# A change to a kernel

A Trainium2 kernel in raw Bass. Each change is traced through the code before it is run; then its result is given, and at the end why.

## The inputs

From the reference program:

~~~python
D_MODEL = 1024
BATCH = 1
SEQ = 512
DEPTH = 1
PLE_DIM = 256
MIX_WIDTH = D_MODEL
ATTN_WIDTH = MIX_WIDTH // 2
SGU_WIDTH = MIX_WIDTH - ATTN_WIDTH
HEAD_DIM = 64
N_ATTN_HEADS = ATTN_WIDTH // HEAD_DIM
N_SGU_GROUPS = 4
SGU_GROUP_DIM = SGU_WIDTH // N_SGU_GROUPS
SGU_CHUNK = 128
DILATION_PAIRS = ((128, 1), (512, 4), (2048, 16))
QBLK = 128
D_FF = ((8 * D_MODEL + 3 * 256 - 1) // (3 * 256)) * 256
PROJ_COLS = 3 * ATTN_WIDTH + 2 * SGU_WIDTH
EPS = 1e-6
NEG = -1e30
DEPTH_2 = 2
N_MIXERS = 2
N_A_LAYERS = (DEPTH_2 + 1) // 2
N_B_LAYERS = DEPTH_2 // 2
Q_BLOCK = 128
SB_HEADS = 16
SB_HEAD_DIM = D_MODEL // SB_HEADS
DSA_HEADS = 16
DSA_LATENT = 128
DSA_V_DIM = D_MODEL // DSA_HEADS
IDX_HEADS = 8
IDX_DIM = 64
TOPK_MAX = 256
DSA_IN = DSA_HEADS * DSA_LATENT + DSA_LATENT + IDX_HEADS * IDX_DIM + IDX_DIM + IDX_HEADS
NUM_BUCKETS = 32
MAX_DISTANCE = 128
FFN_DIM = 2816
CONV_W = 3
RMS_EPS = 1e-6
NEG_2 = -1e30
_drawn_inputs = setup_inputs
def setup_inputs(seed=0):
    out = dict(first_inputs(seed))
    for name, value in second_inputs(seed + 1).items():
        if name != "x":
            out[name + "_2"] = value
    return out
def setup_inputs(seed=0):
    import zlib
    import numpy as np
    out = dict(_drawn_inputs(seed))
    spreads = {}
    factors = {'sgu_ln_g': 3.478,
     'sgu_ln_b': 6.822,
     'b_pe_gate': 8.0,
     'ada_b_2': 6.372,
     'norm_mix_2': 6.356,
     'norm_ffn_2': 4.896,
     'dsa_q_norm_2': 8.0,
     'dsa_k_norm_2': 8.0,
     'rel_bias_2': 5.067,
     'ffn_conv_b_2': 8.0}
    for name, (base, spread) in spreads.items():
        noise = np.random.default_rng([zlib.crc32(name.encode()), seed]).standard_normal(out[name].shape)
        drawn = base * np.exp(spread * noise) if base else spread * noise
        out[name] = __import__('jax').numpy.asarray(drawn.astype(out[name].dtype))
    for name, factor in factors.items():
        out[name] = (out[name] * factor).astype(out[name].dtype)
    return out
~~~

## The kernel

This version passes the check below. Parts that the changes do not touch are left out, as marked.

~~~python
from contextlib import ExitStack
import math
import numpy as np
import concourse.bass as bass
from concourse import mybir
F32 = mybir.dt.float32
F32R = mybir.dt.float32r
BF16 = mybir.dt.bfloat16
U32 = mybir.dt.uint32
ACT = mybir.ActivationFunctionType
ALU = mybir.AluOpType
P = 128
S = 512
D = 1024
DC = D // P
TT = S // P
ATT = 512
A_HEADS, A_HD = 8, 64
GROUPS = 4
# ... lines 20 to 24 left out
IDX_HEADS, IDX_DIM = 8, 64
# ... lines 26 to 34 left out
MOD = 6 * DC
SPAN = 640
ADA_STEP = 12
# ... lines 38 to 80 left out
    before = 0
# ... lines 82 to 97 left out
def two_blocks(nc, x_in, p_in, vecs_in, stream_in, ada_in, consts_in, bias_in, onehot_in, rel_in,
# ... lines 99 to 104 left out
    with ctx:
# ... lines 106 to 111 left out
        big = sb("big", [P, 24, S])
        tmp = sb("tmp", [P, 4, S])
        with ExitStack() as first:
            y = sb("y", [P, DC, S], F32, first)
            bias = sb("bias", [P, DC, S], F32, first)
# ... lines 117 to 132 left out
        mods = sb("mods", [P, 2 * MOD])
# ... lines 134 to 137 left out
        neg_max = sb("neg_max", [P, n_stat])
        den = sb("den", [P, n_stat])
        rden = sb("rden", [P, n_stat])
# ... lines 141 to 145 left out
        with ExitStack() as first:
            sgu_g = sb("sgu_g", [P, P], F32, first)
            sgu_b = sb("sgu_b", [P, P], F32, first)
            bs = sb("bs", [P, GROUPS, P], F32, first)
            ws = sb("ws", [P, GROUPS, P], F32, first)
# ... lines 151 to 153 left out
        with ExitStack() as first:
            cond = sb("cond", [P, D], F32, first)
# ... lines 156 to 159 left out
            lat_lo = sb("lat_lo", [P, S], F32R, second)
            ctx.push(second.pop_all())
        bank = [ctx.enter_context(nc.psum_tensor(f"bank{i}", [P, S], F32)) for i in range(6)]
# ... lines 163 to 168 stand in the diff
        neg_suffix = consts[:, 3, :]
        upper = consts[:, 4, :]
        causal = consts[:, 5, :]
# ... lines 172 to 176 left out
        def mod(layer, which, c):
            return mods[:, layer * MOD + which * DC + c:layer * MOD + which * DC + c + 1]
# ... lines 179 to 184 left out
        block_done = sem("block_done")
# ... lines 186 to 197 left out
        rms_ready, inverse_step, rstd_ready = sem("rms_ready"), sem("inverse_step"), sem("rstd_ready")
# ... lines 199 to 203 left out
        mixed_ready, mixed_step, sgu_ready = sem("mixed_ready"), sem("mixed_step"), sem("sgu_ready")
        post_step = sem("post_step")
        silu_ready, conv_base, conv_step, hidden_ready = sem("silu_ready"), sem("conv_base"), sem("conv_step"), sem("hidden_ready")
        cond_ready, ada_done, ada_copied, mods_ready = sem("cond_ready"), sem("ada_done"), sem("ada_copied"), sem("mods_ready")
        ada_landed = [sem(f"ada_landed{j}") for j in range(4)]
# ... lines 209 to 219 left out
        def freed(name, n):
            eng, before = FREED[name]
            if eng == "x":
                return x_ready, X_AT[name] + n
            return banks_free[eng], 4 + before[eng] + n
# ... lines 225 to 232 left out
        def pe_begin(pe, name):
            before = FREED[name][1]
            pe.wait_ge(banks_free["act"], 4 + before["act"])
            pe.wait_ge(banks_free["dve"], 4 + before["dve"])
# ... lines 237 to 252 left out
        def pe_tile_pair(pe, name, j, chunks, high, low, start=True, stop=True, after=None):
            tiles = [(bank[j + n], (START[name] + j + n) % SPLIT) for n in range(2)]
            for n in range(2):
                pe.wait_ge(split_ready, START[name] + 1 + j + n)
                pe.wait_ge(*freed(name, j + n - 3))
            for k in chunks:
# ... lines 259 to 264 left out
                for o, s in tiles:
                    last = stop and k == chunks[-1]
                    m = pe.matmul(o[:], w_hi[:, s, cols], a_lo[:, k, :], start=False, stop=last, skip_group_check=True)
                    if last:
                        m.then_inc(block_done, 1)
                if after is not None:
                    after(k)
        def pe_tiles(pe, name, split=None, norm=None):
# ... lines 273 to 275 left out
            if split == "attn":
                for j in (0, 2):
                    pe_tile_pair(pe, name, j, range(4, 8), lambda k: (hi_ready, SPLIT_AT["sgu"] + k - 3), lambda k: low_done("sgu", k - 4), stop=False)
# ... lines 279 to 283 left out
            elif split == "pre_ffn":
                pe_tile_pair(pe, name, 0, range(DC), lambda k: (hi_ready, SPLIT_AT[split] + k + 1), lambda k: low_done(split, k),
                             after=lambda k: k and pe_sum_group(pe, split, k - 1))
                pe_sum_group(pe, split, DC - 1)
                pe_tile(pe, name, 2, 2)
                pe_spread(pe, split)
                pe_tile(pe, name, 3, 3)
                done = 4
            elif split is not None:
                pe_tile_pair(pe, name, 0, range(B_EARLY + 1 if split == "battn" else 0, DC), lambda k: (hi_ready, SPLIT_AT[split] + k + 1), lambda k: low_done(split, k),
                             start=split != "battn")
# ... lines 295 to 297 left out
            if (n - done) // 4 > 1:
                with pe.Fori(done // 4, n // 4) as r:
                    for j in range(4):
                        pe_tile(pe, name, j, r * 4 + j)
# ... lines 302 to 309 stand in the diff
                    s = (START[name] + i) % SPLIT
                    first = name == "z" and b == 0
                    pe.wait_ge(*((half_ready, 1) if first else (split_ready, START[name] + i + 1)))
                    for t, k2 in ([(t, k2) for k2 in range(2) for t in range(TT)] if first else
# ... lines 314 to 319 stand in the diff
                        hi, lo = w_hi[:, s, k2 * S:(k2 + 1) * S], w_lo[:, s, k2 * S:(k2 + 1) * S]
                        xh, xl = a_hi[:, k, t * P:(t + 1) * P], a_lo[:, k, t * P:(t + 1) * P]
# ... lines 322 to 328 stand in the diff
        def sum_columns(name):
            return (bank[0] if name in ("post_ffn", "mix1") else bank[4])[:, 0:TT]
        def pe_sum_group(pe, name, g):
# ... lines 332 to 340 left out
        def pe_spread_rows(pe):
            for t in range(TT):
                m = pe.matmul(rstd_bank[:, t * P:(t + 1) * P], rms[:, 1, t:t + 1].broadcast_to([P, P]), ident, start=True, stop=True)
            return m
        def pe_spread(pe, name):
            pe.wait_ge(inverse_step, 5 * inverse_index(name) + 5)
            pe_spread_rows(pe).then_inc(rstd_ready, 1)
        def pe_norm(pe, name, first=0):
            for g in range(first, len(NORM_GROUPS[name])):
                pe_sum_group(pe, name, g)
            pe_spread(pe, name)
        def pe_down(pe, name, n, norm=None):
            def chunk(j, i, start=False):
# ... lines 354 to 357 left out
                for c in (4, 5, 6, 7, 0, 1, 2, 3) if start else range(DC):
                    if start and c == 0:
                        pe_begin(pe, {"down1": "pe_proj", "down2": "qi", "down3": "end"}[name])
                    m = pe_three_passes(pe, bank[c][:], w_hi[:, s, c * P:(c + 1) * P], w_lo[:, s, c * P:(c + 1) * P],
                                        hi, lo, start, False, skip_group_check=True)
                    if c == (3 if start else DC - 1):
                        m.then_inc(block_done, 1)
# ... lines 365 to 373 left out
            for c in range(DC):
                for i in last:
# ... lines 376 to 378 left out
                    if c == DC - 1:
                        m.then_inc(block_done, 1)
                if c < DC - 1:
                    m.then_inc(down_done, 1)
                if norm and c in (3, 5, 7):
# ... lines 384 to 390 stand in the diff
        d_sems, d_units = attention("d", D_HEADS)
        index_rows = squares[IDX_DIM:IDX_DIM + IDX_HEADS, 1, :]
        lat_sums = bank[7][:, 0:TT]
# ... lines 394 to 396 left out
        def q_tokens(g, t):
            return big[:, 4 * (g + 1) + t, :] if g < 3 else probs_t[:, t, :]
        def index_buf(n):
# ... lines 400 to 433 stand in the diff
            h, i = units[u]
            pe.wait_ge(sems["copied"], u + 1)
            if h >= 4 and i == 0:
                pe.wait_ge(sems["evac"], h // 2 - 1)
            for j in range(i + 1):
                for side in range(2):
                    o = out_bank(h)[64 * side:64 * side + 64, i * P:(i + 1) * P]
                    m = pe.matmul(o, big[:, 8 + j, (h - 1 + side) * A_HD:(h + side) * A_HD], y[:, (u - 1 + side) % 4, j * P:(j + 1) * P],
# ... lines 442 to 491 stand in the diff
                if step < n:
                    h, i = units[step]
                    cols = P * (i + 1)
                    if step >= 3:
                        pe.wait_ge(sems["masked"], step - 2)
# ... lines 497 to 500 left out
                    masked = mask is not None and i
                    m = pe.matmul(b[:, 0:cols], queries(h, i), keys(h, cols), start=True, stop=not masked)
                    if masked:
                        m = pe.matmul(b[:, 0:cols], ident_b[:], mask(i, cols), start=False, stop=True)
                    m.then_inc(sems["scores"], 1)
                if 3 <= step < n + 3:
                    u = step - 3
                    h, i = units[u]
                    pe.wait_ge(sems["normed"], u + 1)
                    if u >= 2:
                        pe.wait_ge(sems["copied"], u - 1)
                    for j in range(i + 1):
                        m = pe.transpose(bank[(3, 5)[u % 2]][:, j * P:(j + 1) * P], tmp[:, u % 4, j * P:(j + 1) * P], ident)
                    m.then_inc(sems["turned"], 1)
                if step >= 4 and step % 2:
                    u = step - 4
                    h, i = units[u]
                    pe.wait_ge(sems["copied"], u + 1)
# ... lines 519 to 526 left out
        def dve_attention(v, sems, units, tables, base, low=None, scaled=False):
            for step in range(len(units) + 5):
                if low is not None and step >= 5 and units[step - 5][0] % 2 and units[step - 5][1] == TT - 1:
                    low(v, units[step - 5][0] // 2)
                if step < len(units):
# ... lines 532 to 534 left out
                    v.wait_ge(sems["scaled" if scaled else "scores"], u + 1)
                    if u >= 4 and not scaled:
                        v.wait_ge(sems["turned"], u - 3)
                    v.tensor_tensor_reduce(tmp[:, u % 4, 0:cols], (tmp[:, u % 4, :] if scaled else bank[u % 3])[:, 0:cols], tables(h, cols),
                                           -1.0, 3e38, ALU.add, ALU.min, neg_max[:, base + u:base + u + 1]).then_inc(sems["masked"], 1)
# ... lines 540 to 543 left out
                    v.wait_ge(sems["exp"], u + 1)
                    v.reciprocal(rden[:, base + u:base + u + 1], den[:, base + u:base + u + 1]).then_inc(sems["rden"], 1)
                    v.wait_ge(sems["rden"], u + 1)
                    v.tensor_scalar(tmp[:, u % 4, 0:cols], tmp[:, u % 4, 0:cols], rden[:, base + u:base + u + 1], None,
                                    ALU.mult).then_inc(sems["normed"], 1)
        def act_attention(a, sems, units, probs, base, evacuate, scale=None):
            late = scale is not None
            for step in range(len(units) + 3 + late):
# ... lines 552 to 555 left out
                    a.wait_ge(sems["scores"], u + 1)
                    if u >= 4:
                        a.wait_ge(sems["turned"], u - 3)
                    a.activation(tmp[:, u % 4, 0:cols], bank[u % 3][:, 0:cols], ACT.Copy, scale=scale(h, i)).then_inc(sems["scaled"], 1)
                if late <= step < len(units) + late:
# ... lines 561 to 563 left out
                    a.wait_ge(sems["masked"], u + 1)
                    a.activation(tmp[:, u % 4, 0:cols], tmp[:, u % 4, 0:cols], ACT.Exp, bias=neg_max[:, base + u:base + u + 1],
                                 scale=-1.0, accum_out=den[:, base + u:base + u + 1]).then_inc(sems["exp"], 1)
# ... lines 567 to 570 left out
                    a.wait_ge(sems["turned"], u + 1)
                    if u >= 4:
                        a.wait_ge(sems["out"], u - 3)
                    a.activation(probs(u)[:, 0:cols], bank[(3, 5)[u % 2]][:, 0:cols], ACT.Copy).then_inc(sems["copied"], 1)
# ... lines 575 to 581 left out
            sem(f"b_{k}") for k in ("scores", "neg_abs", "exp", "ln", "softplus", "high", "low", "logits", "weights", "out", "evac"))
# ... lines 583 to 606 left out
        def pe_stick(pe):
# ... lines 608 to 634 left out
            def suffixes(c):
                for u in range(B_UNITS):
                    pe.wait_ge(b_lo, B_UNITS * c + max(u + 1, 3))
                    for side in range(2):
                        for j in range(TT):
# ... lines 640 to 642 left out
                            for j2 in range(j, TT):
                                u2, at2 = b_place(side, j2)
                                w = S - P * j2
                                first = at + P * (j2 - j)
# ... lines 647 to 778 left out
        def inverse_index(name):
            return NORM_INDEX[name] + 5 * (name == "ffn1")
        def act_rms(a, name):
            a.wait_ge(inverse_step, 5 * inverse_index(name) + 1)
            a.activation(rms[:, 0, :], inverse_steps(name)[:, 1, :], ACT.Sqrt).then_inc(rms_ready, 1)
# ... lines 784 to 798 left out
        def dve_diag(v, name, add=True, wait=True):
            s = NORM_INDEX[name]
            if add:
                dve_add_squares(v, name)
            v.wait_ge(group_used, GROUP_AT[name] + len(NORM_GROUPS[name]))
            dve_inverse(v, inverse_steps(name), rms, sum_columns(name), P * NORM_CHUNKS[name], (rms_ready, s + 1), inverse_index(name))
            if wait:
                v.wait_ge(rstd_ready, s + 1)
        def dve_add_square(v, name, c):
            g, place, added = square_place(name, c)
            if place:
                v.wait_ge(sq_ready, SQUARE_AT[name] + c + 1)
                if place > 1:
                    v.wait_ge(sq_added, added)
                group = square_sum[:, (GROUP_AT[name] + g) % 2, :]
                v.tensor_tensor(group, group, square_buf(name, added), ALU.add).then_inc(sq_added, 1)
# ... lines 815 to 826 left out
        def write_low(e, sem_done, split, c, shift=None, first=0):
# ... lines 828 to 833 left out
        def dve_scale_split(v, name, split, chunks, srcs, gain, shift=None, first=0):
# ... lines 835 to 912 left out
        def _(pool):
            def split(j, s, b, turn, wait=True, pieces=1):
# ... lines 915 to 967 left out
            for g in range(3):
# ... lines 969 to 971 left out
                pool.wait_ge(inverse_step, 5 * (10 + g) + 5)
# ... lines 973 to 980 left out
        def _(pe):
# ... lines 982 to 984 left out
            pe_token_tiles(pe, "z", split="pre_mix")
# ... lines 986 to 992 left out
            m.then_inc(rel_row, 1)
            pe_tiles(pe, "u")
            pe_tiles(pe, "q")
# ... lines 996 to 1014 stand in the diff
                pe_sum_group(pe, "attn", g)
            pe_tiles(pe, "out1", "attn", norm="post_mix")
# ... lines 1017 to 1022 left out
            pe.wait_ge(inverse_step, 5 * NORM_INDEX["post_ffn"] + 1)
            pe_begin(pe, "pe_proj")
            pe.wait_ge(*low_done("p", 1))
            for b in range(2):
                s = (START["pe_proj"] + b) % SPLIT
                pe.wait_ge(split_ready, START["pe_proj"] + b + 1)
                for t in range(4):
                    pe.wait_ge(*freed("pe_proj", 4 * b + t - 3))
# ... lines 1031 to 1034 left out
                    m.then_inc(*((pe_ready, 1) if t < 3 else (block_done, 1)))
# ... lines 1036 to 1048 left out
            def index_scores(n):
                i, h = 1 + n // IDX_HEADS, n % IDX_HEADS
                cols = P * (i + 1)
                if n == 0:
                    pe.wait_ge(*freed("ki", 1))
# ... lines 1054 to 1138 left out
        def ada_load(a, n, m):
            a.dma_start(y_flat[:, m * D:(m + 1) * D], ada_in[bass.ds(n, 1)].rearrange("o p k -> (o p) k")).then_inc(ada_landed[m], 16)
        def act_conv(a, layer):
            phase = "gu2" if layer == 0 else "gu3"
            a.preload_act_table(ACT.Silu)
            def turn(r, split=False):
                for jj in range(2):
                    a.wait_ge(hidden_ready, layer * FC + jj + 1 + 2 * r)
                    for g in range(2):
# ... lines 1148 to 1150 left out
                        a.activation(tmp[:, n, :], bank[n][:], ACT.Identity, bias=vecs[:, bass.ds(r * 16 + (col + 3), 1)],
                                     scale=vecs[:, bass.ds(r * 16 + (col + 2), 1)]).then_inc(conv_base, 1)
# ... lines 1153 to 1165 left out
        def act_stream_squares(a, name, n, tile_ready, done):
            for c in range(DC):
# ... lines 1168 to 1170 left out
                a.activation(y[:, c, :], b, ACT.Copy).then_inc(done, 1)
        @block.scalar
        def _(a):
# ... lines 1174 to 1178 left out
            for c in range(DC + 1):
                if c < DC:
                    a.wait_ge(x_landed[c * X_PARTS // DC], 16)
                    a.activation(a_hi[:, c, :], x[:, c, :], ACT.Copy, scale=vec("ln_pre_mix", c)).then_inc(hi_ready, 1)
# ... lines 1183 to 1191 left out
            a.dma_start(ws[:], ws_in).then_inc(rows_landed, 16)
            a.dma_start(cond[:], c_in.partition_broadcast(P)).then_inc(cond_landed, 16)
            a.dma_start(bias[:], bias_in).then_inc(bias_landed, 16)
            a.dma_start(big[:, 22:24, :], p_in).then_inc(p_landed, 16)
            a.preload_act_table(ACT.Gelu_apprx_tanh)
            a.wait_ge(first_kept, 1)
            for t in range(TT):
                act_tile(a, "z", t, START["z"] + 3, big[:, 16 + t, :], ACT.Gelu_apprx_tanh, scale=first_rstd[:, t:t + 1])
            a.wait_ge(rstd_ready, NORM_INDEX["pre_mix"] + 1)
            a.activation(first_rows[:], rstd_bank[:], ACT.Copy).then_inc(first_spread, 1)
            a.wait_ge(rel_row, 1)
            for n in range(2):
                a.activation(y_flat[0:D_HEADS, n * (SPAN // 2):(n + 1) * (SPAN // 2)], bank[6 + n][0:D_HEADS, 0:SPAN // 2],
                             ACT.Copy).then_inc(rel_copied, 1)
            a.wait_ge(rel_copied, 2)
            a.dma_start(scratch, y_flat[0:D_HEADS, 0:SPAN]).then_inc(rel_stored, 16)
            for c in range(4):
                a.wait_ge(*freed("u", c + 1))
                a.activation(big[:, 12 + c, :], big[:, 12 + c, :], ACT.Gelu_apprx_tanh).then_inc(gated, 1)
                if c == 0:
                    a.wait_ge(z_step, 33)
# ... lines 1213 to 1228 stand in the diff
            act_rms(a, "attn")
            act_high(a, "attn", 4)
            act_stream_squares(a, "post_mix", 4, lambda c: a.wait_ge(block_done, START["out1"] + c + 1), banks_free["act"])
            act_rms(a, "post_mix")
            for c in range(DC + 1):
                if c < DC:
                    a.wait_ge(*x_done("post_mix", c))
                    a.activation(a_hi[:, c, :], x[:, c, :], ACT.Copy, scale=vec("ln_pre_ffn", c)).then_inc(hi_ready, 1)
                if c:
                    act_square(a, "pre_ffn", c - 1, x[:, c - 1, :])
            act_rms(a, "pre_ffn")
            a.preload_act_table(ACT.Silu)
            a.wait_ge(rstd_ready, NORM_INDEX["pre_ffn"] + 1)
            a.activation(gate_rstd, rstd_bank[:], ACT.Copy).then_inc(rstd_kept, 1)
            def silu_tile(jj, scaled, loads):
                for n in loads:
                    a.wait_ge(ada_done, n[0] - 3)
                    ada_load(a, *n)
                a.wait_ge(banks_free["dve"], scaled)
# ... lines 1248 to 1260 left out
            for k in range(2):
                a.activation(a_hi[:, 6 + k, :], big[:, 22 + k, :], ACT.Copy).then_inc(hi_ready, 1)
            a.wait_ge(ada_done, 2 * MOD)
            act_stream_squares(a, "post_ffn", 8, lambda c: wait_down(a, 0, c), down_taken)
            act_rms(a, "post_ffn")
            def projected(c):
                if c % 4 < 3:
                    a.wait_ge(pe_ready, 3 * (c // 4) + c % 4 + 1)
                else:
                    a.wait_ge(block_done, START["pe_proj"] + c // 4 + 1)
                a.activation(big[:, c, :], bank[c % 4][:], ACT.Copy).then_inc(banks_free["act"], 1)
# ... lines 1272 to 1330 left out
            def token_squares(g, t):
# ... lines 1332 to 1334 left out
                for h in range(4):
                    n = 4 * TT * g + 4 * t + h
                    m = a.activation(tmp[:, t % 2, h * P:(h + 1) * P], q_tokens(g, t)[:, h * P:(h + 1) * P], ACT.Square,
                                     accum_out=q_sums[:, n:n + 1])
# ... lines 1339 to 1351 left out
            a.activation(wi[:].rearrange("p t h -> p (t h)"), bank[4][:, 0:TT * IDX_HEADS], ACT.Copy,
                         scale=IDX_HEADS ** -0.5).then_inc(wi_taken, 1)
# ... lines 1354 to 1384 left out
            for h in range(2):
                if h:
                    q_root(3)
                    a.preload_act_table(ACT.Exp)
                for t in range(TT):
                    if h == 0 or t < 3:
                        a.wait_ge(uv_ready, 4 * h + t + 1)
                    else:
                        a.wait_ge(block_done, START["uv"] + 1)
                    a.activation(big[:, 16 + 2 * t + h, :], bank[t][:], ACT.Copy).then_inc(banks_free["act"], 1)
            def d_evacuate(a, c):
                a.activation(a_hi[:, c, :], bank[6 + c % 2][:], ACT.Copy).then_inc(hi_ready, 1)
            place_queries(3, range(2))
            act_attention(a, d_sems, d_units, lambda u: probs_t[:, u % 4, :], n_stat // 2, d_evacuate)
            act_x_squares(a, "ffn1", "out3")
            act_rms(a, "ffn1")
# ... lines 1401 to 1409 stand in the diff
        def dve_conv(v, layer):
            phase = "gu2" if layer == 0 else "gu3"
            def turn(r, split=False):
                for jj in range(2):
                    for g in range(2):
# ... lines 1415 to 1417 left out
                        v.scalar_tensor_tensor(tmp[:, n, 1:S], bank[n][:, 0:S - 1], vecs[:, bass.ds(r * 16 + (col + 1), 1)],
                                               tmp[:, n, 1:S], ALU.mult, ALU.add).then_inc(conv_step, 1)
                        v.wait_ge(conv_step, layer * 2 * FC + n + 1 + 4 * r)
                        v.scalar_tensor_tensor(tmp[:, n, 2:S], bank[n][:, 0:S - 2], vecs[:, bass.ds(r * 16 + col, 1)],
                                               tmp[:, n, 2:S], ALU.mult, ALU.add).then_inc(banks_free["dve"], 1)
                    counter, value = freed(phase, 2 * jj + 2)
                    v.wait_ge(counter, value + 4 * r)
                    v.wait_ge(silu_ready, FC + layer * FC + jj + 1 + 2 * r)
                    v.tensor_tensor(big[:, bass.ds(r * 2 + jj, 1), :].rearrange("p o s -> p (o s)"), tmp[:, 2 * jj, :],
                                    tmp[:, 2 * jj + 1, :], ALU.mult).then_inc(hidden_ready, 1)
                    if split and jj == 0:
# ... lines 1429 to 1431 left out
            turn(FC // 2 - 1, split=True)
        def dve_residual(v, update, layer, which, ready, n, norm=None):
            slow = n == 4
            for c in range(DC):
# ... lines 1436 to 1438 left out
                v.scalar_tensor_tensor(x[:, c, :], bank[c % n][:], mod(layer, which, c), x[:, c, :], ALU.mult,
                                       ALU.add).then_inc(x_ready, 1)
# ... lines 1441 to 1445 left out
        def _(v):
# ... lines 1447 to 1455 left out
            dve_diag(v, "pre_mix", add=False, wait=False)
# ... lines 1457 to 1459 left out
            def scaled_tile(name, c, dst, factor):
                v.wait_ge(block_done, START[name] + c + 1)
                v.scalar_tensor_tensor(dst, bank[c][:], factor, first_rows[:], ALU.mult, ALU.mult).then_inc(banks_free["dve"], 1)
            def gate_tile(c):
                scaled_tile("u", c, big[:, 12 + c, :], 1.0)
            def query_tile(c):
                scaled_tile("q", c, big[:, c, :], A_HD ** -0.5)
            v.wait_ge(rows_landed, 64)
            v.tensor_tensor(ws[:], ws[:], upper.unsqueeze(1).broadcast_to([P, GROUPS, P]), ALU.mult).then_inc(ws_masked, 1)
            for t in range(TT):
                v.wait_ge(*freed("z", t + 1))
# ... lines 1471 to 1478 left out
            v.tensor_scalar(z_rstd[:], z_mv[:, :, 1], EPS, None, ALU.add).then_inc(z_step, 16)
            v.wait_ge(z_step, 32)
            v.reciprocal(z_rstd[:], z_rstd[:]).then_inc(z_step, 1)
            v.tensor_copy(ident_b[:], ident).then_inc(masks_ready, 1)
# ... lines 1483 to 1487 left out
            for n in range(16):
# ... lines 1489 to 1492 left out
                v.tensor_scalar(zg, zg, z_mv[:, n, 0:1], z_rstd[:, n:n + 1], ALU.subtract, ALU.mult).then_inc(z_normed, 1)
            for t in range(TT):
                zt = big[:, 16 + t, :].rearrange("p (g i) -> p g i", g=GROUPS)
                v.wait_ge(z_normed, 16 + 4 * t + 4)
                v.tensor_tensor(zt, zt, sgu_g[:].unsqueeze(1).broadcast_to([P, GROUPS, P]), ALU.mult).then_inc(z_step, 1)
            for t in range(TT):
# ... lines 1499 to 1521 stand in the diff
            dve_scale_split(v, "sgu", "sgu", 4, lambda c: big[:, 12 + c, :], lambda c: vec("sgu_out_norm", c), first=4)
            dve_diag(v, "attn", add=False)
            dve_scale_split(v, "attn", "attn", 4, lambda c: big[:, c, :], lambda c: vec("attn_out_norm", c))
            dve_diag(v, "post_mix")
            def low_of_unscaled(c):
                v.wait_ge(hi_ready, SPLIT_AT["pre_ffn"] + c + 1)
                v.scalar_tensor_tensor(a_lo[:, c, :], x[:, c, :], vec("ln_pre_ffn", c), f32(a_hi[:, c, :]), ALU.mult,
                                       ALU.subtract).then_inc(lo_ready, 1)
            for c in range(DC):
                if c - 4 in X_POOL:
                    v.wait_ge(*x_done("post_mix", c - 4))
                v.scalar_tensor_tensor(tmp[:, c % 4, :], y[:, c, :], vec("ln_post_mix", c), rstd_bank[:], ALU.mult, ALU.mult).then_inc(post_step, 1)
# ... lines 1534 to 1539 left out
            dve_diag(v, "pre_ffn", add=False, wait=False)
            v.wait_ge(rstd_kept, 1)
            def scale_gate(jj, block):
                v.wait_ge(block_done, block)
                v.tensor_tensor(tmp[:, 2 * jj, :], bank[2 * jj][:], gate_rstd, ALU.mult).then_inc(banks_free["dve"], 1)
            def product(jj, silus, block, scaled, place):
                v.wait_ge(block_done, block)
                v.tensor_tensor(tmp[:, 2 * jj + 1, :], bank[2 * jj + 1][:], gate_rstd, ALU.mult).then_inc(banks_free["dve"], 1)
                v.wait_ge(banks_free["dve"], scaled)
                v.wait_ge(silu_ready, silus)
                v.tensor_tensor(place, tmp[:, 2 * jj, :], tmp[:, 2 * jj + 1, :], ALU.mult).then_inc(hidden_made, 1)
            with v.Fori(0, FC // 4) as r:
                for turn in range(2):
                    for jj in range(2):
                        n = 2 * turn + jj
                        scale_gate(jj, START["gu1"] + 2 * n + 1 + 8 * r)
                        for q in range(3 * n, 3 * n + 3):
                            v.wait_ge(ada_landed[q % 4], r * 48 + 16 * (ADA_STEP // 4 + 1 + q // 4))
# ... lines 1558 to 1562 left out
                v.wait_ge(ada_done, r * ADA_TURN + (ADA_STEP + ADA_TURN))
                v.tensor_copy(mods[:, bass.ds(r * ADA_TURN + ADA_STEP, ADA_TURN)], ada_part[:]).then_inc(ada_copied, 1)
# ... lines 1565 to 1637 left out
            def top_round(n):
                i, turn = 1 + n // (TOPK // 8), n % (TOPK // 8)
                cols = P * (i + 1)
                scores = big[:, 20 + i, 0:cols]
# ... lines 1642 to 1701 left out
    tiles = {"ident": row == col, "ones": np.ones((P, P)), "neg_ones": -np.ones((P, P)),
             "neg_suffix": np.where(row >= col, -1.0, 0.0), "upper": col >= row,
             "causal": np.where(col > row, NEG, 0.0), "strict": np.where(row >= col, NEG, 0.0)}
# ... lines 1705 to 1792 left out
~~~

## The check

Each version is built for the chip and then run in the instruction-level simulator with its race detector on. The run must end, and the outputs must be finite and agree with the reference within bounds. A version can fail by a data race, a semaphore race, a deadlock, NaN or inf, wrong values, a read of memory that it has not written, or a refusal by the build. The simulator fills memory that was never written with NaN and refuses most reads of bytes that still belong to an earlier tile. The race detector takes semaphore waits and drains, with what follows from them, as order. Queue order serves between TensorE's matmuls and transposes, except in the row-tile case below; on another engine it does not order a compute instruction's write after an earlier compute instruction's read, whatever the distance. It also counts as data races, when nothing orders them, two engines on one PSUM bank and 32-partition quadrant, reads included; two matmuls from different row tiles of one tiling mode into one bank and quadrant; and two Pool instructions in which different Q7 cores both read or both write the same 16 partitions, the cores being counted from each operand's start partition. A wait on an engine's compute instruction covers its earlier compute instructions. Most reads of SBUF or PSUM bytes last written under another tensor's name are refused, padding included.

## Change 1, to the kernel above

~~~diff
--- before.py
+++ after.py
@@ -163,6 +163,7 @@
         last_banks = ctx.enter_context(nc.psum_tensor("bank6", [P, 2, S], F32))
         bank += [last_banks[:, i, :] for i in range(2)]
         rstd_bank = bank[5]
+        cond_bank = last_banks[:].rearrange("p n s -> p (n s)")
         ident = consts[:, 0, :]
         ones = consts[:, 1, :]
         neg_ones = consts[:, 2, :]
@@ -302,8 +303,9 @@
                 done = n // 4 * 4
             for i in range(done, n):
                 pe_tile(pe, name, i % 4, i, norm=norm if i == n - 1 else None)
-        def pe_token_tiles(pe, name, halves=1, split=None):
-            pe_begin(pe, name)
+        def pe_token_tiles(pe, name, halves=1, split=None, between=None):
+            if name != "v":
+                pe_begin(pe, name)
             for h in range(halves):
                 for b in range(4):
                     i = 4 * h + b
@@ -314,6 +316,8 @@
                                   [(t, k2) for t in range(TT) for k2 in range(2)]):
                         if h and b == k2 == 0:
                             pe.wait_ge(*freed(name, t + 1))
+                        if name == "v" and b == k2 == 0:
+                            pe.wait_ge(*freed("k", t + 1))
                         if first and k2 and t == 0:
                             pe.wait_ge(split_ready, START[name] + i + 1)
                         k = 2 * b + k2
@@ -322,7 +326,10 @@
                         if split and h == t == 0:
                             pe.wait_ge(*low_done(split, k))
                         m = pe_three_passes(pe, bank[t][:], xh, xl, hi, lo, k == 0, k == DC - 1)
-                    m.then_inc(block_done, 1)
+                        if t == TT - 1 and k2:
+                            m.then_inc(block_done, 1)
+                        if between and k2:
+                            between(pe, 4 * b + t + 1)
                     if name == "z" and b == 2:
                         pe.wait_ge(consts_landed, 16)
                         pe_sum_group(pe, "pre_mix", 0)
@@ -384,7 +391,7 @@
                     pe_sum_group(pe, norm, c // 2 - 1)
         def attention(name, heads):
             sems = {k: sem(f"{name}_{k}") for k in
-                    ("scores", "scaled", "masked", "exp", "rden", "normed", "turned", "copied", "out", "evac")}
+                    ("scores", "scaled", "masked", "exp", "rden", "normed", "turned", "copied", "copied_late", "out", "evac")}
             units = [(2 * pair + side, i) for pair in range(heads // 2) for i in range(TT) for side in range(2)]
             return sems, units
         a_sems, a_units = attention("a", A_HEADS)
@@ -400,34 +407,66 @@
             return probs_t[:, n % 4, :] if n % 8 < 4 else big[:, 12 + n % 4, :]
         def out_bank(h):
             return bank[6 + (h // 2) % 2]
-        A_BANKS, A_NORM, A_TURN, A_COPY = (0, 1, 2, 4), 2, 4, 3
+        A_FIRST = 2 * TT
+        A_BANKS, A_TURN, A_COPY, A_NORM = (0, 1, 2, 4), 4, 3, 2
         def half(h):
             return slice(64 * (h % 2), 64 * (h % 2) + 64)
         def a_weights(u):
             return tmp[:, u % 4, :] if u % 8 < 4 else y[:, 4 + u % 4, :]
+        def a_scores(u):
+            return bank[(4, 6)[u % 2] if u < A_FIRST else A_BANKS[u % 4]]
+        def a_exps(u):
+            return a_scores(u) if u < A_FIRST else a_weights(u)
+        def a_turned(u):
+            return bank[(5, 7 if u < 4 else 3)[u % 2]]
+        def a_copied(u):
+            return (a_sems["copied_late"], u - 3) if 4 <= u < A_FIRST else (a_sems["copied"], u + 1 if u < 4 else u - 3)
+        def pe_scores(pe, first):
+            for u in (first, first + 1):
+                h, i = a_units[u]
+                cols = P * (i + 1)
+                pe.matmul(a_scores(u)[:, 0:cols], big[half(h), h // 2, i * P:(i + 1) * P],
+                          big[half(h), 16 + h // 2, 0:cols], start=True, stop=True).then_inc(a_sems["scores"], 1)
+        def pe_turn(pe, u):
+            pe.wait_ge(a_sems["normed"], u + 1)
+            if u >= 2:
+                pe.wait_ge(*a_copied(u - 2))
+            for j in range(a_units[u][1] + 1):
+                m = pe.transpose(a_turned(u)[:, j * P:(j + 1) * P], a_weights(u)[:, j * P:(j + 1) * P], ident)
+            m.then_inc(a_sems["turned"], 1)
+        def pe_first_pair(pe, p):
+            if p in (3, 7, 10, 13):
+                first = 2 * (3, 7, 10, 13).index(p)
+                if first == 0:
+                    pe.wait_ge(inverse_step, 5 * inverse_index("sgu") + 1)
+                    pe.wait_ge(ada_done, ADA_STEP)
+                    pe.wait_ge(*freed("k", 4))
+                else:
+                    pe.wait_ge(a_sems["normed"], first)
+                pe_scores(pe, first)
+            if p in (10, 14):
+                for u in ((0, 1) if p == 10 else (2, 3)):
+                    pe_turn(pe, u)
         def pe_pairs(pe):
-            sems, units = a_sems, a_units
-            n = len(units)
-            for step in range(n + A_TURN + 2):
+            n = len(a_units)
+            pe_turn(pe, 4)
+            for step in range(A_FIRST, n + A_TURN + 2):
                 if step < n and step % 2 == 0:
-                    for u in (step, step + 1):
-                        h, i = units[u]
-                        cols = P * (i + 1)
-                        if u >= 4:
-                            pe.wait_ge(sems["masked"], u - 3)
-                        pe.matmul(bank[A_BANKS[u % 4]][:, 0:cols], big[half(h), h // 2, i * P:(i + 1) * P],
-                                  big[half(h), 16 + h // 2, 0:cols], start=True, stop=True).then_inc(sems["scores"], 1)
-                if A_TURN <= step < n + A_TURN:
-                    u = step - A_TURN
-                    h, i = units[u]
-                    pe.wait_ge(sems["normed"], u + 1)
-                    if u >= 2:
-                        pe.wait_ge(sems["copied"], u - 1)
-                    for j in range(i + 1):
-                        m = pe.transpose(bank[(3, 5)[u % 2]][:, j * P:(j + 1) * P], a_weights(u)[:, j * P:(j + 1) * P], ident)
-                    m.then_inc(sems["turned"], 1)
+                    if step == A_FIRST:
+                        pe.wait_ge(*freed("v", 2))
+                    elif step == A_FIRST + 2:
+                        pe.wait_ge(a_sems["normed"], A_FIRST)
+                    else:
+                        pe.wait_ge(a_sems["masked"], step - 2)
+                    pe_scores(pe, step)
+                if step == A_FIRST + 1:
+                    pe.wait_ge(*freed("v", 4))
+                    pe.wait_ge(a_sems["normed"], A_FIRST)
+                    pe_outputs(pe, 1)
+                if A_FIRST < step < n + A_TURN:
+                    pe_turn(pe, step - A_TURN)
                 u = step - A_TURN - 2
-                if u >= 0 and u % 2:
+                if u % 2:
                     pe_outputs(pe, u)
         def pe_outputs(pe, u):
             sems, units = a_sems, a_units
@@ -442,50 +481,67 @@
                                   start=j == 0, stop=j == i)
                     if j == i:
                         m.then_inc(sems["out"], 1)
+        def dve_mask(v, u):
+            h, i = a_units[u]
+            cols = P * (i + 1)
+            v.wait_ge(a_sems["scores"], u + 1)
+            if u >= 8:
+                v.wait_ge(a_sems["turned"], u - 7)
+            v.tensor_tensor_reduce(a_weights(u)[:, 0:cols], a_scores(u)[:, 0:cols], bias[:, h, S - cols:S],
+                                   -1.0, 3e38, ALU.add, ALU.min, neg_max[:, u:u + 1]).then_inc(a_sems["masked"], 1)
+        def dve_norm(v, u):
+            cols = P * (a_units[u][1] + 1)
+            v.wait_ge(a_sems["exp"], u + 1)
+            v.reciprocal(rden[:, u:u + 1], den[:, u:u + 1]).then_inc(a_sems["rden"], 1)
+            v.wait_ge(a_sems["rden"], u + 1)
+            v.tensor_scalar(a_weights(u)[:, 0:cols], a_exps(u)[:, 0:cols], rden[:, u:u + 1], None,
+                            ALU.mult).then_inc(a_sems["normed"], 1)
         def dve_pairs(v):
-            sems, units = a_sems, a_units
-            for step in range(len(units) + A_NORM):
-                if step < len(units):
-                    u = step
-                    h, i = units[u]
-                    cols = P * (i + 1)
-                    v.wait_ge(sems["scores"], u + 1)
-                    if u >= 8:
-                        v.wait_ge(sems["turned"], u - 7)
-                    v.tensor_tensor_reduce(a_weights(u)[:, 0:cols], bank[A_BANKS[u % 4]][:, 0:cols], bias[:, h, S - cols:S],
-                                           -1.0, 3e38, ALU.add, ALU.min, neg_max[:, u:u + 1]).then_inc(sems["masked"], 1)
-                if step >= A_NORM:
-                    u = step - A_NORM
-                    h, i = units[u]
-                    cols = P * (i + 1)
-                    v.wait_ge(sems["exp"], u + 1)
-                    v.reciprocal(rden[:, u:u + 1], den[:, u:u + 1]).then_inc(sems["rden"], 1)
-                    v.wait_ge(sems["rden"], u + 1)
-                    v.tensor_scalar(a_weights(u)[:, 0:cols], a_weights(u)[:, 0:cols], rden[:, u:u + 1], None,
-                                    ALU.mult).then_inc(sems["normed"], 1)
+            n = len(a_units)
+            for u in range(0, A_FIRST, 2):
+                dve_mask(v, u)
+                dve_mask(v, u + 1)
+                dve_norm(v, u)
+                dve_norm(v, u + 1)
+            for step in range(A_FIRST, n + A_NORM):
+                if step < n:
+                    dve_mask(v, step)
+                if step - A_NORM >= A_FIRST:
+                    dve_norm(v, step - A_NORM)
+                for u in {A_FIRST + 1: (4, 5), A_FIRST + 2: (6,), A_FIRST + 3: (7,)}.get(step, ()):
+                    cols = P * (a_units[u][1] + 1)
+                    v.wait_ge(a_sems["turned"], u + 1)
+                    v.wait_ge(a_sems["out"], u - 3)
+                    v.tensor_copy(y[:, u % 4, 0:cols], a_turned(u)[:, 0:cols]).then_inc(a_sems["copied_late"], 1)
+        def act_exp(a, u):
+            cols = P * (a_units[u][1] + 1)
+            a.wait_ge(a_sems["masked"], u + 1)
+            a.activation(a_exps(u)[:, 0:cols], a_weights(u)[:, 0:cols], ACT.Exp, bias=neg_max[:, u:u + 1],
+                         scale=-1.0, accum_out=den[:, u:u + 1]).then_inc(a_sems["exp"], 1)
+        def act_copy(a, u):
+            cols = P * (a_units[u][1] + 1)
+            a.wait_ge(a_sems["turned"], u + 1)
+            if u >= 4:
+                a.wait_ge(a_sems["out"], u - 3)
+            a.activation(y[:, u % 4, 0:cols], a_turned(u)[:, 0:cols], ACT.Copy).then_inc(a_sems["copied"], 1)
+        def act_first_pair(a):
+            for u in range(A_FIRST):
+                act_exp(a, u)
+                if u in (5, 7):
+                    act_copy(a, u - 5)
+                    act_copy(a, u - 4)
         def act_pairs(a):
-            sems, units = a_sems, a_units
-            for step in range(len(units) + A_COPY + 2):
-                if step < len(units):
-                    u = step
-                    h, i = units[u]
-                    cols = P * (i + 1)
-                    a.wait_ge(sems["masked"], u + 1)
-                    a.activation(a_weights(u)[:, 0:cols], a_weights(u)[:, 0:cols], ACT.Exp, bias=neg_max[:, u:u + 1],
-                                 scale=-1.0, accum_out=den[:, u:u + 1]).then_inc(sems["exp"], 1)
-                if A_COPY <= step < len(units) + A_COPY:
-                    u = step - A_COPY
-                    h, i = units[u]
-                    cols = P * (i + 1)
-                    a.wait_ge(sems["turned"], u + 1)
-                    if u >= 4:
-                        a.wait_ge(sems["out"], u - 3)
-                    a.activation(y[:, u % 4, 0:cols], bank[(3, 5)[u % 2]][:, 0:cols], ACT.Copy).then_inc(sems["copied"], 1)
+            n = len(a_units)
+            for step in range(A_FIRST, n + A_COPY + 2):
+                if step < n:
+                    act_exp(a, step)
+                if A_FIRST <= step - A_COPY < n:
+                    act_copy(a, step - A_COPY)
                 u = step - A_COPY - 2
-                if u >= 0 and units[u] == (units[u][0] // 2 * 2 + 1, TT - 1):
-                    c = units[u][0] // 2
-                    a.wait_ge(sems["out"], u + 1)
-                    a.activation(big[:, c, :], bank[6 + c % 2][:], ACT.Copy).then_inc(sems["evac"], 1)
+                if u >= 0 and a_units[u] == (a_units[u][0] // 2 * 2 + 1, TT - 1):
+                    c = a_units[u][0] // 2
+                    a.wait_ge(a_sems["out"], u + 1)
+                    a.activation(big[:, c, :], bank[6 + c % 2][:], ACT.Copy).then_inc(a_sems["evac"], 1)
         def pe_attention(pe, sems, units, queries, keys, values, probs, mask, evacuated, ready=()):
             n = len(units)
             for step in range(n + 4):
@@ -996,19 +1052,17 @@
             pe.wait_ge(z_normed, 2 * 16 + TT)
             pe.wait_ge(ws_masked, 1)
             for g in range(GROUPS):
-                if g == 3:
-                    pe.wait_ge(mixed_step, 1)
+                if g >= 2:
+                    pe.wait_ge(mixed_step, g - 1)
                 for i in range(TT):
-                    m = pe.matmul(bank[5 + g % 3][:, i * P:(i + 1) * P], big[:, 16 + i, g * P:(g + 1) * P], ws[:, g, :],
+                    m = pe.matmul(bank[4 + g % 2][:, i * P:(i + 1) * P], big[:, 16 + i, g * P:(g + 1) * P], ws[:, g, :],
                                   start=True, stop=True)
                 m.then_inc(mixed_ready, 1)
             pe_tiles(pe, "k")
             pe.wait_ge(masks_ready, 5)
-            pe_token_tiles(pe, "v")
+            pe.wait_ge(mixed_step, 4)
             pe_sum_group(pe, "sgu", 0)
-            pe.wait_ge(*freed("v", 4))
-            pe.wait_ge(mixed_step, 4)
-            pe.wait_ge(inverse_step, 5 * inverse_index("sgu") + 1)
+            pe_token_tiles(pe, "v", between=pe_first_pair)
             pe_pairs(pe)
             pe_spread(pe, "sgu")
             for g in range(2):
@@ -1213,16 +1267,23 @@
                     a.activation(z_rstd[:], z_rstd[:], ACT.Sqrt).then_inc(z_std, 1)
             a.wait_ge(cond_landed, 16)
             a.activation(cond[:], cond[:], ACT.Silu).then_inc(cond_ready, 1)
+            a.wait_ge(cond_ready, 1)
+            for n in range(2):
+                a.activation(last_banks[:, n, :], cond[:, n * S:(n + 1) * S], ACT.Copy).then_inc(cond_ready, 1)
             a.wait_ge(rel_stored, 16)
-            for n in range(4):
-                ada_load(a, n, n)
-            for n in range(4, ADA_STEP):
-                a.wait_ge(ada_done, n - 3)
-                ada_load(a, n, n % 4)
+            def load_columns(first, end):
+                for n in range(first, end):
+                    if n >= 4:
+                        a.wait_ge(ada_done, n - 3)
+                    ada_load(a, n, n % 4)
+            load_columns(0, 9)
             act_squares(a, "sgu", [big[:, 12 + c, :] for c in range(4)], lambda c: (sgu_ready, c + 1))
+            load_columns(9, ADA_STEP)
+            act_rms(a, "sgu")
+            a.preload_act_table(ACT.Exp)
+            act_first_pair(a)
             for t in range(TT):
                 act_tile(a, "v", t, START["v"] + 3, big[:, 8 + t, :], scale=first_rstd[:, t:t + 1])
-            act_rms(a, "sgu")
             act_pairs(a)
             act_squares(a, "attn", [big[:, c, :] for c in range(4)], lambda c: (a_sems["evac"], c + 1))
             act_high(a, "sgu", 4, first=4)
@@ -1401,9 +1462,9 @@
             act_high(a, "ffn1", DC, shift=lambda c: mod(1, 3, c))
             act_conv(a, 1)
             act_split_hidden(a, "down3")
-        def dve_ada(v, m, column):
+        def dve_ada(v, m, column, factors=None):
             w = y_flat[:, m * D:(m + 1) * D]
-            v.tensor_tensor_reduce(w, w, cond[:], 1.0, 0.0, ALU.mult, ALU.add, column).then_inc(ada_done, 1)
+            v.tensor_tensor_reduce(w, w, cond[:] if factors is None else factors, 1.0, 0.0, ALU.mult, ALU.add, column).then_inc(ada_done, 1)
         def dve_ada_column(v, n):
             v.wait_ge(ada_landed[n % 4], 16 * (n // 4 + 1))
             dve_ada(v, n % 4, mods[:, n:n + 1])
@@ -1499,23 +1560,43 @@
                 zt = big[:, 16 + t, :].rearrange("p (g i) -> p g i", g=GROUPS)
                 v.wait_ge(z_step, 33 + t + 1)
                 v.tensor_tensor(zt, zt, sgu_b[:].unsqueeze(1).broadcast_to([P, GROUPS, P]), ALU.add).then_inc(z_normed, 1)
-            for c in range(4):
-                query_tile(c)
+            v.wait_ge(cond_ready, 3)
+            def columns(*ns):
+                for n in ns:
+                    v.wait_ge(ada_landed[n % 4], 16 * (n // 4 + 1))
+                    dve_ada(v, n % 4, mods[:, n:n + 1], cond_bank)
+            query_tile(0)
+            columns(0, 1)
+            query_tile(1)
+            columns(2, 3)
+            query_tile(2)
+            columns(4)
+            query_tile(3)
             for g in range(GROUPS):
                 v.wait_ge(mixed_ready, g + 1)
-                v.tensor_tensor(tmp[:, g, :].rearrange("p (t i) -> p t i", t=TT), bank[5 + g % 3][:].rearrange("p (t i) -> p t i", t=TT),
+                v.tensor_tensor(tmp[:, g, :].rearrange("p (t i) -> p t i", t=TT), bank[4 + g % 2][:].rearrange("p (t i) -> p t i", t=TT),
                                 bs[:, g, :].unsqueeze(1).broadcast_to([P, TT, P]), ALU.add).then_inc(mixed_step, 1)
                 v.wait_ge(mixed_step, g + 1)
                 if g == 0:
                     v.wait_ge(gated, 4)
                 v.tensor_tensor(big[:, 12 + g, :], big[:, 12 + g, :], tmp[:, g, :], ALU.mult).then_inc(sgu_ready, 1)
-            v.wait_ge(cond_ready, 1)
-            for n in range(ADA_STEP):
-                if n % 2 == 0 and n < 8:
-                    scaled_tile("k", n // 2, big[:, 16 + n // 2, :], 1.0)
-                dve_ada_column(v, n)
-            dve_diag(v, "sgu", wait=False)
+            def key_tile(c):
+                scaled_tile("k", c, big[:, 16 + c, :], 1.0)
+            columns(5, 6)
+            dve_add_square(v, "sgu", 1)
+            key_tile(0)
+            dve_add_square(v, "sgu", 2)
+            columns(7, 8)
+            dve_add_square(v, "sgu", 3)
+            key_tile(1)
+            columns(9)
+            key_tile(2)
+            columns(10, 11)
+            key_tile(3)
+            dve_diag(v, "sgu", add=False, wait=False)
             v.wait_ge(bias_landed, 16)
+            v.wait_ge(sgu_ready, 4)
+            v.wait_ge(ada_done, ADA_STEP)
             dve_pairs(v)
             dve_add_squares(v, "attn")
             v.wait_ge(rstd_ready, NORM_INDEX["sgu"] + 1)
~~~

### Trace

1. Inventory, in diff order.
 - Hunk 1: `cond_bank` is a flat [P, 1024] view of banks 6 and 7.
 - Hunks 2 to 4: `pe_token_tiles` skips `pe_begin` for "v", waits `freed("k", t+1)` per bank, moves the `block_done` increment inside the loop, and calls `between`.
 - Hunk 5: new semaphore "copied_late".
 - Hunk 6: the first pair (`A_FIRST = 8`) scores into banks 4 and 6, turns into banks 5, 7 and 3, and splits its copies between ACT and DVE; `pe_pairs` is rewritten.
 - Hunk 7: DVE and ACT pair loops are rewritten; `a_sems["copied"]` loses units 4 to 7.
 - Hunk 8: SGU mixing uses banks 4 and 5; the sum group precedes "v".
 - Hunk 9: ACT copies `cond` to banks 6 and 7; loads, squares, root and first pair are reordered.
 - Hunks 10 and 11: `dve_ada` takes `factors`; DVE interleaves columns, query and key tiles, and square adds.

2. `cond_bank`. ACT waits `cond_ready` 1, writes each 512-column half into banks 6 and 7, and reaches `cond_ready` 3. DVE waits for 3. Those banks held the relative-bias rows, read by ACT before `a.wait_ge(rel_copied, 2)`. The reduce takes `w` from SBUF and one PSUM tensor, within VectorE's limit of one PSUM tensor input stated in the Trainium skill's PSUM page. The next writers of banks 6 and 7 are scores and turns behind `pe.wait_ge(ada_done, ADA_STEP)`, so all 12 reads are finished.

3. Can the `block_done` increment move its count? For (t outer, k2 inner) it fires at t = 3, k2 = 1, once per b. For z with b = 0, k2 is outer and the last trip is again t = 3, k2 = 1. The count is one per b, as before.

4. Mixing banks. g = 2 waits `mixed_step` 1 and g = 3 waits 2, matching reuse of banks 4 and 5. The SGU sum goes to bank 4 after `pe.wait_ge(mixed_step, 4)`. Scores 0 enter bank 4 after `inverse_step` shows that DVE read the sum.

5. Could the ada loads lock up? ACT loads 0 to 8; load 8 waits `ada_done` 5. DVE performs columns 0 to 4 before mixing, giving 5. Squares follow `sgu_ready`; DVE then needs landings 5 to 8, already issued. Loads 9, 10 and 11 wait 6, 7 and 8, reached by columns 5 to 8, before DVE asks for column 9. The square adds between need only ACT squares and DVE's own earlier adds, as far as printed. No cycle here.

6. "v" without `pe_begin`: banks 0 to 3 each wait `freed("k", t + 1)` on the first write. Key tiles on DVE do not depend on v.

7. First pair on PE. p = 3: scores 0, 1 in banks 4, 6. p = 7: `normed` 2, then scores 2, 3. p = 10: `normed` 4, scores 4, 5, turns 0 (bank 5) and 1 (bank 7). p = 13: `normed` 6, scores 6, 7. p = 14: turns 2, 3 wait `copied` 1 and 2. ACT copies 0, 1 after exp 5, whose scores were issued at p = 10; it copies 2, 3 after exp 7, issued at p = 13. `copied` becomes 4. DVE normalises out of the same score bank before its reuse. This stretch ends.

8. `pe_pairs` start. Turn 4 goes to bank 5 and waits `copied` 3. Step 8: `freed("v", 2)`, scores 8, 9 in banks 0, 1. Step 9: `freed("v", 4)`, `normed` 8, `pe_outputs(1)` into bank 6. Turn 5 goes to bank 3 behind `copied` 4; bank 3 was freed by v. Then u = 9 - 6 = 3, so `pe_outputs(3)`.

9. What does `pe_outputs` wait on? The lines between the two hunks are unchanged: `h, i = units[u]` then `pe.wait_ge(sems["copied"], u + 1)`, with `sems` being `a_sems`. For u = 1 it wants 2; for u = 3 it wants 4. Both are met. `out` rises by 2 per call, one per side, so it stands at 4.

10. Step 10: scores 10, 11 in banks 2, 4 after `normed` 8. Turn 6 waits `copied_late` 1; DVE at its step 9 copies 4 and 5 after `turned` 5, 6 and `out` 1, 2. DVE step 10 copies 6 after `turned` 7 and `out` 3. Step 11: turn 7 waits `copied_late` 2, met. Then u = 5: `pe_outputs(5)` wants `copied` at least 6.

11. Who raises `copied` to 6? Only `act_copy`. Its units are 0 to 3 in `act_first_pair`, then 8 onward from `if A_FIRST <= step - A_COPY < n`. DVE's copies of units 4 to 7 raise only `copied_late`. So 5 and 6 must come from ACT copies of units 8 and 9.

12. Can ACT copy unit 8? It first waits `a_sems["turned"]` 9. Turn 8 is issued by PE at step 12, `pe_turn(pe, step - A_TURN)`, after `pe_outputs(5)` on the same queue. It also waits `a_sems["out"]` 5, while `out` is 4 until `pe_outputs(5)` runs. Both conditions lie behind the PE wait, so `copied` stays at 4 for ever.

13. Could `a_copied` serve this place? It translates unit 5 to (`copied_late`, 2), but printed `pe_outputs` does not call it; only `pe_turn` does. The semaphore lists are separate, and "d" attention has its own set. The cycle is PE on `copied` >= 6, ACT on `turned` >= 9. DVE copies 7 at step 11, then stops waiting for an ACT result or later scores.

14. Remaining places. Does DVE writing y[:, 4 + u % 4] for units 4 to 7 hit ada data? `v.wait_ge(ada_done, ADA_STEP)` precedes `dve_pairs`. The tmp slots of units 0 to 3 follow `sgu_ready` 4. Late copies into y[:, 0:4] wait `out` u - 3, so the earlier output matmuls have read them. Score banks 0 and 1 at step 12 wait `masked` 10. The exponent outputs in PSUM are fp32, a legal 4-byte ScalarE write.

15. Weighing. No race or unwritten read was found in the printed lines before PE reaches step 11. The cycle does not depend on timing: `pe_outputs(5)` needs two increments that only later PE work can permit. The forecast is a deadlock in the first-to-second pair transition of attention "a".

Verdict before the run: it deadlocks (chance of passing: 3 in 100).

### Result

The version deadlocked.

~~~text
DeadlockException: Deadlock detected!
simulate(): machine quiescent with 37 timeline(s) still parked — deadlock:
  Core 0: PE waits for ACT, ACT waits for PE.
  The program has branches, so an instruction said to be still to come may never run.
  Core 0: PE is stuck at I-1694 (Matmult, kernel.py:480): a_copied (Sem205) is 4 and must be >= 6. ACT I-7554 (Activation, kernel.py:526) would add 1, but comes 1 instruction after I-7553, where ACT is stuck; 23 more instructions would add to it.
  Core 0: ACT is stuck at I-7553 (EventSemaphore, just before kernel.py:5
~~~

## Trying a fix

Steps 10 to 13 found this. The message's `a_copied` is the semaphore `a_sems["copied"]`, 4 against the 6 of `pe_outputs(5)`; I-7553 is likely ACT's wait for unit 8, and 1 + 23 increments are units 8 to 31. `pe_outputs` needs the pair that `a_copied(u)` returns.

~~~diff
--- before.py
+++ after.py
@@ -472,5 +472,5 @@
             sems, units = a_sems, a_units
             h, i = units[u]
-            pe.wait_ge(sems["copied"], u + 1)
+            pe.wait_ge(*a_copied(u))
             if h >= 4 and i == 0:
                 pe.wait_ge(sems["evac"], h // 2 - 1)
~~~

Units 1 and 3 still ask for `copied` 2 and 4, units 5 and 7 for `copied_late` 2 and 4, and unit 31 for `copied` 28, the total ACT reaches. DVE's copies 4 to 7 need only `turned` up to 8 and `out` up to 4, all issued before the waits they serve. The evacuation waits still follow `out` 8. A race that the deadlock cut short remains the main risk, a modest one. Chance of passing: 88 in 100.

The patched version passed the check.

The pass confirms that the wait on `a_copied(u)` cures the fault, and no race that the deadlock had cut short appeared; the patched version was not run on a chip. It gives up no part of the change, and no other printed wait needs mending. The forecast's "need only" is too narrow: DVE's copy of unit 7 also stands behind `dve_mask(v, 11)` and `dve_norm(v, 9)`, which wait for "scores" 12 and "exp" 10.

## Why change 1 failed

A counter reaches a value only through its own increments, so a wait that takes a unit's number for a count holds only while every unit up to that one raises that counter once. The rule comes from the code. Before the change the old `act_pairs` copied all the units on ACT in order and raised "copied" once for each, which made `u + 1` the right count. A chip would hang too: the Trainium skill's page on debugging hangs lists unsatisfiable semaphore waits as a cause.

The trace in hindsight. The forecast of a deadlock was right. Steps 9 to 12 decided it, and they hold: the unchanged wait in `pe_outputs`, the count that stops short, and the ACT copy of unit 8 held behind turn 8.

Step 4 rests partly on left-out lines, the body of `dve_inverse`, and step 5 marks its own limit with "as far as printed". Step 5 also names one column more than loads 9 to 11 need: columns 5 to 7 already bring `ada_done` to 8. That PE reached the stuck output settles that the column loads and the first pair do not deadlock earlier. The trace named no second fault, and the patched version showed none.

To carry over. When a change moves some units' increments to another semaphore or engine, list every wait on the old counter, including those in helper functions left unedited, and recount what each can reach at the first moved unit and at the first unit after them.
